# A change to a kernel

A Trainium2 kernel in Tile for eight cores. Each change is traced through the code before it is run; then its result is given, and at the end why.

## The inputs

From the reference program:

~~~python
D_MODEL = 2048
BATCH = 1
SEQ = 256
DEPTH = 1
GRID_W = 64
NA_HEADS = 8
NA_HEAD_DIM = 128
NA_WIN_ROWS = 8
NA_WIN_COLS = 16
NA_WIDTH = NA_HEADS * NA_HEAD_DIM
MLA_HEADS = 8
MLA_Q_RANK = 512
MLA_KV_RANK = 512
MLA_NOPE_DIM = 128
MLA_ROPE_DIM = 64
MLA_V_DIM = 128
MLA_QK_DIM = MLA_NOPE_DIM + MLA_ROPE_DIM
MLA_WIDTH = MLA_HEADS * MLA_V_DIM
ROPE_THETA = 10000.0
Q_BLOCK = 128
D_FF = 5632
PL_DIM = 256
NORM_EPS = 1e-6
NEG_INF = -1e30
IN_SIZES = (NA_WIDTH, NA_WIDTH, NA_WIDTH, MLA_Q_RANK, MLA_KV_RANK, MLA_ROPE_DIM, D_MODEL, D_MODEL)
N_IN = NA_WIDTH * 3 + MLA_Q_RANK + MLA_KV_RANK + MLA_ROPE_DIM + 2 * D_MODEL
kernel_name = "hybrid_na2d_mla_macaron_encoder"
_first_inputs = setup_float32
_narrow_inputs = setup_float32
~~~

The reference program's inputs, by name, type and shape, before any split over the cores:

~~~text
x: bfloat16 [1, 256, 2048]
p: bfloat16 [1, 1, 256, 256]
ffn1_norm: bfloat16 [1, 2048]
ffn1_w_gate: bfloat16 [1, 2048, 5632]
ffn1_w_up: bfloat16 [1, 2048, 5632]
ffn1_w_down: bfloat16 [1, 5632, 2048]
mix_norm: bfloat16 [1, 2048]
w_in: bfloat16 [1, 2048, 8256]
q_a_norm: bfloat16 [1, 512]
w_uq: bfloat16 [1, 512, 1536]
kv_a_norm: bfloat16 [1, 512]
w_ukv: bfloat16 [1, 512, 2048]
na_rpb: bfloat16 [1, 8, 15, 31]
w_branch_a: bfloat16 [1, 1024, 2048]
w_branch_b: bfloat16 [1, 1024, 2048]
w_out: bfloat16 [1, 2048, 2048]
ffn2_norm: bfloat16 [1, 2048]
ffn2_w_gate: bfloat16 [1, 2048, 5632]
ffn2_w_up: bfloat16 [1, 2048, 5632]
ffn2_w_down: bfloat16 [1, 5632, 2048]
pl_norm: bfloat16 [1, 2048]
w_pl: bfloat16 [1, 256, 2048]
w_pl_gate: bfloat16 [1, 2048, 2048]
final_norm: bfloat16 [2048]
~~~

## The kernel

This version passes the check below. Parts that the changes do not touch are left out, as marked.

~~~python
import ml_dtypes
import numpy as np
import concourse.bass as bass
from concourse import mybir
BF = mybir.dt.bfloat16
F16 = mybir.dt.float16
F32 = mybir.dt.float32
ALU = mybir.AluOpType
ACTF = mybir.ActivationFunctionType
AX = mybir.AxisListType
S8 = ("core_a", "core_b", "hbm")
EPS = 1e-6
D = 2048
def input_shard_spec():
    c3 = (None, None, S8)
    return {
        "ffn1_w_gate": c3, "ffn1_w_up": c3, "ffn1_w_down": c3,
        "ffn2_w_gate": c3, "ffn2_w_up": c3, "ffn2_w_down": c3,
        "mix_norm": (None, S8), "ffn2_norm": (None, S8), "pl_norm": (None, S8),
        "final_norm": (S8,),
        "w_uq": c3, "w_ukv": c3, "na_rpb": (None, S8, None, None),
        "w_branch_a": c3, "w_branch_b": c3, "w_out": c3,
        "w_pl": c3, "w_pl_gate": c3,
    }
# ... lines 25 to 29 left out
    tab = np.concatenate([cos, cos, -sin, sin], 0)
# ... lines 31 to 37 left out
def kernel(tc, ins, outs):
    nc = tc.nc
    E = mybir.EngineType
# ... lines 41 to 43 left out
    scr = nc.dram_tensor("toep", [64, 896], BF)
    glat_d = nc.dram_tensor("glat", [1024], BF)
    with tc.sbuf_pool(name="w", bufs=1) as wp, tc.sbuf_pool(name="a", bufs=1) as ap, \
            tc.sbuf_pool(name="t", bufs=2) as tp, tc.psum_pool(name="ps", bufs=8) as pp:
        def psum(shape, dt=F32):
            return pp.tile(shape, dt, tag="ps", name="ps")
        HG = [ap.tile([128, 8, 256], F16, name=f"HG{j}") for j in range(6)]
        XA = ap.tile([128, 2, 8, 2, 128], F16, name="XA")
        XB = ap.tile([128, 2, 8, 2, 128], F16, name="XB")
        LAT = ap.tile([128, 2, 8, 128], F16, name="LAT")
        OAB = ap.tile([128, 2, 8, 256], F16, name="OAB")
        OA, OB = OAB[:, 0], OAB[:, 1]
        FIN = [HG[t][:].bitcast(BF) for t in range(2)]
        SM = {n: ap.tile([128, 9], F32, name=f"SM{n}") for n in ("m0", "m1", "l0", "l1", "f0", "f1", "p0", "p1", "o0", "o1")}
        shared = [h[:] for h in HG] + [XA[:], XB[:], LAT[:], OAB[:]] + [s[:, 0:8] for s in SM.values()]
        identf = ap.tile([128, 128], F32, name="identf")
        identb = ap.tile([128, 128], BF, name="identb")
        identh = ap.tile([128, 128], F16, name="identh")
        tabs = ap.tile([128, 448], F32, name="tabs")
        selh = ap.tile([128, 128], F16, name="selh")
        ones2k = ap.tile([128, 1], BF, name="ones2k")
        ones512 = ap.tile([128, 1], BF, name="ones512")
        mhalf = ap.tile([128, 2], F32, name="mhalf")
        gall = ap.tile([32, 128], BF, name="gall")
        gT = ap.tile([128, 32], F32, name="gT")
        xtok = OAB[:].rearrange("p a b c -> p a (b c)").bitcast(BF)
        h1 = ap.tile([128, 2, 256], F32, name="h1")
        h3tok = None
        pT = ap.tile([128, 2, 256], BF, name="pT")
        gfb = ap.tile([128, 256], BF, name="gfb")
        bias = ap.tile([128, 2, 256], F32, name="bias")
        W = [wp.tile([128, 16, 1408], BF, name=f"W{i}", tag="W") for i in range(1)]
        wd = [wp.tile([128, 40, 256], BF, name="wd", tag="wd")]
        wd5 = [wp.tile([128, 4, 256], BF, name="wd5", tag="wd5")]
        wq = wp.tile([128, 16, 4, 128], BF, name="wq")
        wkr = wp.tile([128, 16, 128], BF, name="wkr")
        wga = wp.tile([128, 16, 2, 256], BF, name="wga", tag="wga")
        wuq = wp.tile([128, 4, 256], BF, name="wuq")
        wukv = wp.tile([128, 4, 256], BF, name="wukv")
        wpl = wp.tile([128, 2, 256], BF, name="wpl")
        def kp(name):
            return ins[name][0].rearrange("(k p) n -> p k n", p=128)
        with tc.manual_schedule(engines={E.PE, E.Activation, E.DVE, E.Pool, E.SP}):
          with tc.collective(replica_groups=[list(range(8))], shared_outs=shared, sems=36) as cc:
            nsem = [0]
            def bcast(dst, src, pat):
                sem = cc.sems[nsem[0]]
                nsem[0] += 1
                inc = cc.remote_dma_broadcast_einops(dst, src, remote_sem=sem, repeat=pat)
                return sem, inc, dst
            def arrive(tok):
                sem, inc, dst = tok
                cc.wait_inc(sem, inc, acquire=[dst])
            sp, act = nc.sync, nc.scalar
            flight = []
            SYNC = mybir.DependencyInfo(mybir.DependencyClass.Sync, mybir.DependencyReason.DATA)
            def ld(out, in_, lim=1000000):
                i = sp.dma_start(out=out, in_=in_)
                nb = 2 * int(np.prod(out.shape))
                tot = nb
                for p, b in reversed(flight):
                    tot += b
                    if tot > lim:
                        tc.add_manual_dep(i.ins, p.ins.name, SYNC, reason="bound the load queue")
                        break
                flight.append((i, nb))
# ... lines 110 to 112 left out
            warm = ap.tile([128, 256], BF, name="warm")
# ... lines 114 to 118 left out
            def ldw1(k):
                ld(W1[:, k:k + 2, 0:384], G1[:, k:k + 2, 0:384], 1600000)
                ld(W1[:, k:k + 2, 768:1152], U1[:, k:k + 2, 0:384], 1600000)
            def ldx(g):
                ld(xtok[:, :, g * 512:(g + 1) * 512], x2[:, :, g * 512:(g + 1) * 512], 1600000)
# ... lines 124 to 134 left out
            sp.dma_start(out=glat_d[0:512], in_=ins["q_a_norm"][0])
            sp.dma_start(out=glat_d[512:1024], in_=ins["kv_a_norm"][0])
            early = ap.tile([128, 2560], BF, name="early", tag="sgates")
            pad = early[0:64, 0:896].rearrange("p (a b) -> p a b", a=7)
# ... lines 139 to 143 left out
            nc.gpsimd.memset(early[0:64, 0:896], 0.0)
            sp.dma_start(out=pad[:, :, 48:79], in_=ins["na_rpb"][0, 0, 4:11, :].unsqueeze(0).broadcast_to([64, 7, 31]))
            for k in range(0, 16, 4):
                ld(W1[:, k:k + 4, 384:704], G1[:, k:k + 4, 384:704])
                ld(W1[:, k:k + 4, 1152:1408], U1[:, k:k + 4, 384:640])
                ld(W1[:, k:k + 4, 704:768], U1[:, k:k + 4, 640:704])
            act.dma_start(out=gall[16:18, :], in_=ins["mix_norm"][0].rearrange("(k p) -> k p", p=128))
            act.dma_start(out=gall[18:20, :], in_=ins["ffn2_norm"][0].rearrange("(k p) -> k p", p=128))
            act.dma_start(out=gall[20:22, :], in_=ins["pl_norm"][0].rearrange("(k p) -> k p", p=128))
            act.dma_start(out=tabs[:], in_=tabs_d[:, :])
            tab, mask = tabs[:, 0:256], tabs[:, 384:448]
            xo = early[:, 1024:1536].rearrange("p (a b) -> p a b", a=2)
            sp.dma_start(out=xo, in_=x2[:, :, bass.ds(pid * 256, 256)])
            sp.dma_start(out=gall[22:23, :], in_=glat_d[bass.ds(pid * 128, 128)].unsqueeze(0))
            sp.dma_start(out=scr[:, :], in_=early[0:64, 0:896])
            def load_down(wdt, wd5t, name):
                src = ins[name][0].rearrange("(r q) n -> q r n", q=704)
                for j in range(5):
                    for r in range(0, 8, 4):
                        ld(wdt[:, j * 8 + r:j * 8 + r + 4, :], src[j * 128:(j + 1) * 128, r:r + 4, :])
                ld(wd5t[0:64], src[640:704, 0::2, :])
                ld(wd5t[64:128], src[640:704, 1::2, :])
            load_down(wd[0], wd5[0], "ffn1_w_down")
            toep = early[:, 1536:2048].rearrange("p (a b) -> p a b", a=2)
            for t in range(2):
                for b in range(2):
                    r = 2 * t + b
                    src = bass.AP(scr[:, :].tensor, (3 - r) * 128 + 63, [[895, 64], [128, 4], [1, 64]])
                    sp.dma_start(out=toep[64 * b:64 * b + 64, t, :].rearrange("p (i k) -> p i k", i=4), in_=src)
            ptok = early[:, 2048:2560].rearrange("p (a b) -> p a b", a=2)
            sp.dma_start(out=ptok, in_=ins["p"][0, 0].rearrange("(t p) d -> p t d", p=128))
            WI = kp("w_in")
            for j in (3, 0, 1, 2):
                for k in range(0, 16, 8):
                    ld(wq[:, k:k + 8, j, :], WI[:, k:k + 8, bass.ds(pid * 128 + j * 1024, 128)])
                if j == 3:
                    ld(wkr[:, :, 0:64], WI[:, :, 4096:4160])
                    ld(wkr[:, :, 64:96], WI[:, :, 4128:4160])
                    ld(wkr[:, :, 96:128], WI[:, :, 4096:4128])
            for j in range(2):
                for k in range(0, 16, 4):
                    ld(wga[:, k:k + 4, j, :], WI[:, k:k + 4, bass.ds(pid * 256 + 4160 + j * 2048, 256)])
                if j == 0:
                    UQ = kp("w_uq")
                    ld(wuq[:, :, 0:192], UQ)
                    ld(wuq[:, :, 192:224], UQ[:, :, 160:192])
                    ld(wuq[:, :, 224:256], UQ[:, :, 128:160])
                    ld(wukv[:], kp("w_ukv"))
            ld(wpl[:], kp("w_pl"))
            sp.dma_start(out=gfb[:], in_=ins["final_norm"][:].unsqueeze(0).broadcast_to([128, 256]))
            def mm(ps, lhsT, rhs, start, stop):
                nc.tensor.matmul(ps, lhsT, rhs, start=start, stop=stop)
            def rstd_col(dst, ms, n):
                nc.gpsimd.tensor_tensor(dst, ms, mhalf[:, 0:n], op=ALU.pow)
            def bc2(ap2, n=2):
                return ap2.unsqueeze(1).broadcast_to([ap2.shape[0], n, ap2.shape[1]])
            def row_bcast(RBdst, rc_cols):
                n = len(rc_cols)
                ps = psum([128, n * 128])
                for j, c in enumerate(rc_cols):
                    mm(ps[:, j * 128:(j + 1) * 128], c.broadcast_to([128, 128]), identf[:], True, True)
                nc.vector.tensor_copy(RBdst, ps[:])
            nc.vector.tensor_copy(identf[:], identb[:])
# ... lines 207 to 210 left out
            ssx = ap.tile([128, 2, 4], F32, name="ssx")
# ... lines 212 to 232 left out
            rcx = ap.tile([128, 2], F32, name="rcx")
            RBx = ap.tile([128, 256], F32, name="RBx", tag="RBxf")
            def gcol(j):
                return j * 128
            def ucol(j):
                return 768 + j * 128
            def evac_piece(ps, RB, h, off=0, n=256):
                tm = tp.tile([128, 2, 256], F32, name="tm", tag="f2k")
                nc.vector.tensor_tensor(tm[:, :, 0:n], ps, bc2(RB), op=ALU.mult)
                sg = tp.tile([128, 256], F32, name="sg", tag="f1k", bufs=5)
                nc.scalar.activation(sg[:, 0:n], tm[:, 0, 0:n], ACTF.Silu)
                nc.vector.tensor_tensor(h[:, off:off + n], sg[:, 0:n], tm[:, 1, 0:n], op=ALU.mult)
            def evac_half(ps, RB, h):
                tm = tp.tile([128, 2, 256], F32, name="tm", tag="f2k")
                nc.vector.tensor_tensor(tm[:, 0, :], ps, RB, op=ALU.mult)
                sg = tp.tile([128, 256], F32, name="sg", tag="f1k", bufs=5)
                nc.scalar.activation(sg[64:128, :], tm[0:64, 0, :], ACTF.Silu)
                nc.vector.tensor_tensor(h[64:128, :], sg[64:128, :], tm[64:128, 0, :], op=ALU.mult)
            def send_piece(j, h, dt):
                d = HG[j][:] if dt == F16 else HG[j][:].bitcast(dt)
                if j < 5:
                    return bcast(d, h[:], "R p f -> S p R f")
                return bcast(d[0:64], h[64:128, :], "R p f -> S p R f")
            def down(ps, wdt, wd5t, dt, js, t, first, last):
                for j in js:
                    v = HG[j][:] if dt == F16 else HG[j][:].bitcast(dt)
                    for r in range(8 if j < 5 else 4):
                        for m in range(2):
                            w = wdt[:, j * 8 + r, m * 128:(m + 1) * 128] if j < 5 else wd5t[:, r, m * 128:(m + 1) * 128]
                            rr = r if j < 5 else 2 * r
                            mm(ps[:, m, :], w, v[:, rr, t * 128:(t + 1) * 128],
                               first and j == js[0] and r == 0 and m == 0,
                               last and j == js[-1] and r == (7 if j < 5 else 3) and m == 1)
            def fold_half(dt):
                d = HG[5][:] if dt == F16 else HG[5][:].bitcast(dt)
                nc.vector.tensor_copy(d[64:128, 0::2, :], d[0:64, 1::2, :])
            pcs = [psum([128, 2, 256]) for _ in range(3)]
            for k in range(16):
# ... lines 271 to 276 left out
                if k == 9:
                    msx = ap.tile([128, 2], F32, name="msx")
# ... lines 279 to 283 left out
            nc.vector.tensor_copy(identh[:], identf[:])
            nc.scalar.copy(selh[:], tabs[:, 256:384])
            toks = {}
            for j in range(3):
                h = tp.tile([128, 256], F16, name="hp", bufs=3)
                evac_piece(pcs[j][:], RBx[:], h)
                toks[j] = send_piece(j, h, F16)
            for j in (3, 4):
                ps = psum([128, 2, 256])
                for k in range(16):
                    for s in range(2):
                        c = (gcol(j), ucol(j))[s]
                        mm(ps[:, s, :], W1[:, k, c:c + 128], xg[:, k, :], k == 0 and s == 0, k == 15 and s == 1)
                h = tp.tile([128, 256], F16, name="hp", bufs=3)
                evac_piece(ps[:], RBx[:], h)
                toks[j] = send_piece(j, h, F16)
            ps = psum([128, 256])
            for k in range(16):
                mm(ps[:], W1[:, k, 640:768], xg[:, k, :], k == 0, k == 15)
            h = tp.tile([128, 256], F16, name="hp", bufs=3)
            evac_half(ps[:], RBx[:], h)
            toks[5] = send_piece(5, h, F16)
            pso = psum([128, 2, 256], BF)
            for t in range(2):
                for b in range(2):
                    nc.tensor.transpose(pso[:, b, t * 128:(t + 1) * 128], xo[:, t, b * 128:(b + 1) * 128], identb[:])
            psl = psum([128, 32], BF)
            nc.tensor.transpose(psl[:, 0:23], gall[0:23, :], identb[0:23, 0:23])
            nc.scalar.copy(h1[:], pso[:])
            nc.scalar.copy(gT[:, 16:23], psl[:, 16:23])
            psp = psum([128, 2, 256], BF)
            for t in range(2):
                for b in range(2):
                    nc.tensor.transpose(psp[:, b, t * 128:(t + 1) * 128], ptok[:, t, b * 128:(b + 1) * 128], identb[:])
            nc.scalar.copy(pT[:], psp[:])
            def update_send(ps, t, scale, gcol0, dt, dst, smname):
                ts = slice(t * 128, (t + 1) * 128)
                nc.vector.scalar_tensor_tensor(h1[:, :, ts], ps, scale, h1[:, :, ts], op0=ALU.mult, op1=ALU.add)
                hs = tp.tile([128, 2, 128], dt, name="hs")
                nc.scalar.activation(hs[:, 0, :], h1[:, 0, ts], ACTF.Copy, scale=gT[:, gcol0:gcol0 + 1])
                nc.vector.tensor_scalar(hs[:, 1, :], h1[:, 1, ts], gT[:, gcol0 + 1:gcol0 + 2], None, op0=ALU.mult)
                d = dst[:, t] if dt == F16 else dst[:, t].bitcast(dt)
                tk = bcast(d, hs[:], "R p b f -> S p R b f")
                sq = tp.tile([128, 2, 128], BF, name="sq")
                nc.scalar.activation(sq[:], h1[:, :, ts], ACTF.Square)
                return tk, (sq, smname)
            def rowsum(pk):
                sq, smname = pk
                ps = psum([128, 1])
                for b in range(2):
                    mm(ps[:, 0:1], sq[:, b, :], ones2k[:], b == 0, b == 1)
                sc = tp.tile([128, 1], F32, name="sc", bufs=4)
                nc.scalar.copy(sc[:], ps[:, 0:1])
                return bcast(SM[smname][:, 0:8].unsqueeze(2), sc[:], "R p f -> S p R f")
            def rstd_of(smname, dst):
                ms = tp.tile([128, 1], F32, name="ms", bufs=4)
                nc.vector.tensor_reduce(ms[:], SM[smname][:], axis=AX.X, op=ALU.add)
                rstd_col(dst, ms[:], 1)
            psd = [psum([128, 2, 128]) for _ in range(2)]
            for j in (0, 1, 2):
                arrive(toks[j])
            down(psd[0][:], wd[0], wd5[0], F16, [0, 1, 2], 0, True, False)
            down(psd[1][:], wd[0], wd5[0], F16, [0, 1], 1, True, False)
            for j in (3, 4, 5):
                arrive(toks[j])
            fold_half(F16)
            down(psd[0][:], wd[0], wd5[0], F16, [3, 4, 5], 0, False, True)
            tkA, pkA = update_send(psd[0][:], 0, 0.5, 16, F16, XA, "m0")
            down(psd[1][:], wd[0], wd5[0], F16, [2], 1, False, False)
            smA = rowsum(pkA)
            down(psd[1][:], wd[0], wd5[0], F16, [3, 4, 5], 1, False, True)
            tkB, pkB = update_send(psd[1][:], 1, 0.5, 16, F16, XA, "m1")
            W2 = wp.tile([128, 16, 1408], BF, name="W2", tag="W")
            G2, U2 = kp("ffn2_w_gate"), kp("ffn2_w_up")
            for k in range(0, 16):
                ld(W2[:, k, 0:704], G2[:, k, :])
                ld(W2[:, k, 768:1408], U2[:, k, 0:640])
            for k in range(0, 16, 8):
                ld(W2[:, k:k + 8, 704:768], U2[:, k:k + 8, 640:704])
            wmid = wp.tile([128, 40, 256], BF, name="wmid", tag="wd")
            wba, wbb, wo = wmid[:, 0:8, :], wmid[:, 8:16, :], wmid[:, 16:32, :]
            for k in (0, 4):
                ld(wba[:, k:k + 4, :], kp("w_branch_a")[:, k:k + 4, :])
            for k in (0, 4):
                ld(wbb[:, k:k + 4, :], kp("w_branch_b")[:, k:k + 4, :])
            for k in range(0, 16, 4):
                ld(wo[:, k:k + 4, :], kp("w_out")[:, k:k + 4, :])
            nc.scalar.preload_act_table(ACTF.Exp)
            def xk(buf, t, k, dt=F16):
                v = buf[:, t, k // 2, k % 2, :]
                return v if dt == F16 else v.bitcast(dt)
            def proj(ps, wfn, t):
                for k in range(16):
                    mm(ps, wfn(k), xk(XA, t, k), k == 0, k == 15)
            RBm = ap.tile([128, 256], F32, name="RBm")
            rcm = ap.tile([128, 2], F32, name="rcm")
            wl = lambda k: wq[:, k, 3, :]
            wkrf = lambda k: wkr[:, k, :]
            wqf = lambda k: wq[:, k, 0, :]
            wkf = lambda k: wq[:, k, 1, :]
            ps_lat = [None, None]
# ... lines 385 to 387 left out
            krc = ap.tile([128, 256], F16, name="krc")
            tkL = [None, None]
            pkL = [None, None]
            def lat_evac(t):
                ts = slice(t * 128, (t + 1) * 128)
                lg = tp.tile([128, 128], F16, name="lg")
                nc.vector.scalar_tensor_tensor(lg[:], ps_lat[t][:], gT[:, 22:23], RBm[:, ts], op0=ALU.mult, op1=ALU.mult)
                tkL[t] = bcast(LAT[:, t], lg[:], "R p f -> S p R f")
                lt = tp.tile([128, 128], F32, name="lt", tag="f1k", bufs=5)
                nc.vector.tensor_tensor(lt[:], ps_lat[t][:], RBm[:, ts], op=ALU.mult)
                sq = tp.tile([128, 128], BF, name="sql")
                nc.scalar.activation(sq[:], lt[:], ACTF.Square)
                pkL[t] = sq
                kr0 = tp.tile([128, 128], F32, name="kr0", tag="f1k", bufs=5)
                nc.vector.tensor_tensor(kr0[:], ps_kr[t][:], tab[:, ts], op=ALU.mult)
                nc.vector.tensor_tensor(krc[:, ts], kr0[:], RBm[:, ts], op=ALU.mult)
            def lat_rowsum(t):
                ps = psum([128, 1])
                mm(ps[:, 0:1], pkL[t][:], ones512[:], True, True)
                sc = tp.tile([128, 1], F32, name="sc", bufs=4)
                nc.scalar.copy(sc[:], ps[:, 0:1])
                return bcast(SM[f"l{t}"][:, 0:8].unsqueeze(2), sc[:], "R p f -> S p R f")
            qT = ap.tile([128, 256], F16, name="qT")
            kT = ap.tile([128, 256], F16, name="kT")
            ps_v = psum([128, 2, 128])
            vA = ap.tile([128, 2, 128], F16, name="vA")
            def vproj(t):
                for k in range(16):
                    mm(ps_v[:, t, :], xk(XA, t, k), wq[:, k, 2, :], k == 0, k == 15)
                nc.scalar.activation(vA[:, t, :], ps_v[:, t, :], ACTF.Copy, scale=rcm[:, t:t + 1])
            def qk_evac(t):
                ts = slice(t * 128, (t + 1) * 128)
                nc.vector.tensor_tensor(qT[:, ts], ps_q[t][:, 0, :], RBm[:, ts], op=ALU.mult)
                nc.vector.tensor_tensor(kT[:, ts], ps_q[t][:, 1, :], RBm[:, ts], op=ALU.mult)
            arrive(tkA)
            ps_lat[0] = psum([128, 128]); proj(ps_lat[0][:], wl, 0)
            smB = rowsum(pkB)
            ps_kr[0] = psum([128, 128]); proj(ps_kr[0][:], wkrf, 0)
            arrive(smA)
            rstd_of("m0", rcm[:, 0:1])
            ps_q[0] = psum([128, 2, 128]); proj(ps_q[0][:, 0, :], wqf, 0)
            row_bcast(RBm[:, 0:128], [rcm[:, 0:1]])
            lat_evac(0)
            proj(ps_q[0][:, 1, :], wkf, 0)
            qk_evac(0)
            arrive(smB)
            rstd_of("m1", rcm[:, 1:2])
            smL0 = lat_rowsum(0)
            arrive(tkB)
            ps_lat[1] = psum([128, 128]); proj(ps_lat[1][:], wl, 1)
            row_bcast(RBm[:, 128:256], [rcm[:, 1:2]])
            ps_kr[1] = psum([128, 128]); proj(ps_kr[1][:], wkrf, 1)
            lat_evac(1)
            ps_q[1] = psum([128, 2, 128]); proj(ps_q[1][:, 0, :], wqf, 1)
            smL1 = lat_rowsum(1)
            proj(ps_q[1][:, 1, :], wkf, 1)
            qk_evac(1)
            vproj(0)
            vproj(1)
            sg = ap.tile([128, 4, 256], F32, name="sgates", tag="sgates")
            gps = {}
            def gate(i, ks=range(16)):
                s, m = i // 2, i % 2
                if i not in gps:
                    gps[i] = psum([128, 256])
                ps = gps[i]
                for k in ks:
                    mm(ps[:], wga[:, k, s, m * 128:(m + 1) * 128], XA[:, :, k // 2, k % 2, :], k == 0, k == 15)
                if 15 in ks:
                    nc.vector.tensor_tensor(sg[:, i, :], ps[:], RBm[:], op=ALU.mult)
            def softmax(ps, t, scale, use_bias):
                nm = tp.tile([128, 1], F32, name="nm", bufs=4)
                ssum = tp.tile([128, 1], F32, name="ssum", bufs=4)
                pe = tp.tile([128, 256], F32, name="pe", tag="f1k", bufs=5)
                if use_bias:
                    sc = tp.tile([128, 256], F32, name="scb", tag="f1k", bufs=5)
# ... lines 464 to 471 left out
                ph = tp.tile([128, 256], F16, name="ph", bufs=4)
                nc.vector.tensor_scalar(ph[:], pe[:], ssum[:], None, op0=ALU.mult)
                return ph
            def attn_tr(phs):
                psT = psum([128, 2, 256], F16)
                for t in range(2):
                    for kt in range(2):
                        nc.tensor.transpose(psT[:, kt, t * 128:(t + 1) * 128], phs[t][:, kt * 128:(kt + 1) * 128], identh[:])
                pt = tp.tile([128, 2, 256], F16, name="pt")
                nc.vector.tensor_copy(pt[:], psT[:])
                return pt
            def attn_pv(pt, v, dst):
                pso = psum([128, 256])
                for kt in range(2):
                    mm(pso[:], v[:, kt, :], pt[:, kt, :], kt == 0, kt == 1)
                oh = tp.tile([128, 256], F16, name="oh")
                nc.vector.tensor_copy(oh[:], pso[:])
                return bcast(dst, oh[:], "R p f -> S p R f")
            sc_na = 128.0 ** -0.5
            sc_ml = 192.0 ** -0.5
            nc.vector.tensor_tensor(bias[:].rearrange("p t (i k) -> p (t i) k", k=64),
                                    toep.rearrange("p t (i k) -> p (t i) k", k=64), bc2(mask, 8), op=ALU.add)
            pss = psum([128, 2, 256])
            for t in range(2):
                mm(pss[:, t, :], qT[:, t * 128:(t + 1) * 128], kT[:], True, True)
            psk = psum([128, 256])
            mm(psk[:], selh[:], krc[:], True, True)
            krr = ap.tile([128, 256], F16, name="krr")
            nc.scalar.copy(krr[:], psk[:])
# ... lines 501 to 506 left out
            msl = ap.tile([128, 4], F32, name="msl")
            rcl = ap.tile([128, 4], F32, name="rcl")
# ... lines 509 to 514 left out
            RBl = ap.tile([128, 2, 256], F32, name="RBl")
# ... lines 516 to 528 left out
            qn = ap.tile([128, 256], F16, name="qn")
            qr = ap.tile([128, 256], F16, name="qr")
            kn = ap.tile([128, 256], F16, name="kn")
            vB = ap.tile([128, 2, 128], F16, name="vB")
            nc.vector.tensor_tensor(qn[:], ps_u[:, 0, :], RBl[:, 0, :], op=ALU.mult)
            nc.vector.tensor_tensor(kn[:], ps_kn[:], RBl[:, 1, :], op=ALU.mult)
            qr0 = tp.tile([128, 256], F32, name="qr0", tag="f1k", bufs=5)
# ... lines 536 to 543 left out
            for t in range(2):
                mm(psm[:, t, :], qn[:, t * 128:(t + 1) * 128], kn[:], True, False)
                mm(psm[:, t, :], qr[:, t * 128:(t + 1) * 128], krr[:], False, True)
            phB = [softmax(psm[:, t, :], t, sc_ml, False) for t in range(2)]
            nc.scalar.preload_act_table(ACTF.Sigmoid)
# ... lines 549 to 551 left out
            gate(3, range(0, 8))
            tkOB = attn_pv(ptB, vB, OB)
            gate(3, range(8, 16))
            nc.scalar.activation(sg[:, 3, :], sg[:, 3, :], ACTF.Sigmoid)
            nc.scalar.preload_act_table(ACTF.Silu)
            arrive(tkOA)
            psA = psum([128, 2, 256])
            for m in range(2):
                for r in range(8):
                    mm(psA[:, m, :], wba[:, r, m * 128:(m + 1) * 128], OA[:, r, :], r == 0, r == 7)
            t1 = ap.tile([128, 2, 256], F32, name="t1", tag="t1")
            nc.vector.tensor_tensor(t1[:], psA[:], sg[:, 0:2, :], op=ALU.mult)
            arrive(tkOB)
            tkM = [None, None]
            for t in range(2):
                ts = slice(t * 128, (t + 1) * 128)
                psB = psum([128, 2, 128])
                for m in range(2):
                    for r in range(8):
                        mm(psB[:, m, :], wbb[:, r, m * 128:(m + 1) * 128], OB[:, r, ts], r == 0, r == 7)
                t2 = tp.tile([128, 2, 128], F32, name="t2", tag="f1k", bufs=5)
                nc.vector.tensor_tensor(t2[:], psB[:], sg[:, 2:4, ts], op=ALU.mult)
                mg = tp.tile([128, 2, 128], F16, name="mg")
                nc.vector.tensor_tensor(mg[:], t2[:], t1[:, :, ts], op=ALU.add)
                tkM[t] = bcast(XB[:, t], mg[:], "R p b f -> S p R b f")
            wd2 = wp.tile([128, 40, 256], BF, name="wd2", tag="wd")
            wd52 = wp.tile([128, 4, 256], BF, name="wd52", tag="wd5")
            load_down(wd2, wd52, "ffn2_w_down")
            wplg = wp.tile([128, 16, 256], BF, name="wplg", tag="wga")
            for k in range(0, 16, 8):
                ld(wplg[:, k:k + 8, :], kp("w_pl_gate")[:, k:k + 8, :])
            tkH = [None, None]
            pkH = [None, None]
            smF = [None, None]
            for t in range(2):
                arrive(tkM[t])
                psw = psum([128, 2, 128])
                for m in range(2):
                    for k in range(16):
                        mm(psw[:, m, :], wo[:, k, m * 128:(m + 1) * 128], xk(XB, t, k), k == 0, k == 15)
                    if t == 1 and m == 0:
                        smF[0] = rowsum(pkH[0])
                tkH[t], pkH[t] = update_send(psw[:], t, 1.0, 18, BF, XA, f"f{t}")
            smF[1] = rowsum(pkH[1])
            RBf = ap.tile([128, 256], F32, name="RBf", tag="RBxf")
            rcf = ap.tile([128, 2], F32, name="rcf")
            h0 = tp.tile([128, 256], BF, name="hp", bufs=3)
            toks = {}
            def ffn2_rb(t):
                ts = slice(t * 128, (t + 1) * 128)
                arrive(smF[t])
                rstd_of(f"f{t}", rcf[:, t:t + 1])
                row_bcast(RBf[:, ts], [rcf[:, t:t + 1]])
                evac_piece(ps0[t][:], RBf[:, ts], h0, t * 128, 128)
            ps0 = [None, None]
            for t in range(2):
                arrive(tkH[t])
                ps0[t] = psum([128, 2, 128])
                for s in range(2):
# ... lines 611 to 613 left out
                    if t == 1 and s == 0:
                        ffn2_rb(0)
            xa2 = lambda k: XA[:, :, k // 2, k % 2, :].bitcast(BF)
            for j in (1, 2, 3, 4):
                ps = psum([128, 2, 256])
                for s in range(2):
                    c = (gcol(j), ucol(j))[s]
                    for k in range(16):
                        mm(ps[:, s, :], W2[:, k, c:c + 128], xa2(k), k == 0, k == 15)
                    if j == 1 and s == 0:
                        ffn2_rb(1)
                        toks[0] = send_piece(0, h0, BF)
                h = tp.tile([128, 256], BF, name="hp", bufs=3)
                evac_piece(ps[:], RBf[:], h)
                toks[j] = send_piece(j, h, BF)
            ps = psum([128, 256])
            for k in range(16):
                mm(ps[:], W2[:, k, 640:768], xa2(k), k == 0, k == 15)
            h = tp.tile([128, 256], BF, name="hp", bufs=3)
            evac_half(ps[:], RBf[:], h)
            toks[5] = send_piece(5, h, BF)
            nc.scalar.preload_act_table(ACTF.Sigmoid)
            psd = [psum([128, 2, 128]) for _ in range(2)]
            for j in (0, 1, 2, 3):
                arrive(toks[j])
            down(psd[0][:], wd2, wd52, BF, [0, 1, 2, 3], 0, True, False)
            down(psd[1][:], wd2, wd52, BF, [0, 1], 1, True, False)
            for j in (4, 5):
                arrive(toks[j])
            fold_half(BF)
            down(psd[0][:], wd2, wd52, BF, [4, 5], 0, False, True)
# ... lines 645 to 653 left out
            h3tok = ap.tile([128, 2, 256], F32, name="h3tok", tag="t1")
            plv = ap.tile([128, 2, 256], F32, name="plv", tag="sgates")
            rcp = ap.tile([128, 2], F32, name="rcp")
            tkF = [None, None]
            tkS = [None, None]
            def to_tok(t):
                ts = slice(t * 128, (t + 1) * 128)
                pst = psum([128, 256])
                for b in range(2):
                    nc.tensor.transpose(pst[:, b * 128:(b + 1) * 128], h1[:, b, ts], identf[:])
                nc.vector.tensor_copy(h3tok[:, t, :], pst[:])
                ps = psum([128, 256])
                for b in range(2):
                    mm(ps[:], pT[:, b, ts], wpl[:, b, :], b == 0, b == 1)
                nc.scalar.copy(plv[:, t, :], ps[:])
            for t in range(2):
# ... lines 670 to 677 left out
                if t == 0:
                    to_tok(0)
                arrive(smP[t])
                rstd_of(f"p{t}", rcp[:, t:t + 1])
                sgp = tp.tile([128, 256], F32, name="sgp", tag="f1k", bufs=5)
                nc.scalar.activation(sgp[:], ps[:], ACTF.Sigmoid, scale=rcp[:, t:t + 1])
                h4 = tp.tile([128, 256], F32, name="h4", tag="f1k", bufs=5)
                nc.vector.tensor_tensor(h4[:], sgp[:], plv[:, t, :], op=ALU.mult)
                nc.vector.tensor_tensor(h4[:], h4[:], h3tok[:, t, :], op=ALU.add)
                fs = tp.tile([128, 256], BF, name="fs")
                so = tp.tile([128, 1], F32, name="so")
                sqf = tp.tile([128, 256], F32, name="sqf", tag="f1k", bufs=5)
                nc.scalar.activation(sqf[:], h4[:], ACTF.Square, scale=D ** -0.5, accum_out=so[:])
                nc.vector.tensor_tensor(fs[:], h4[:], gfb[:], op=ALU.mult)
                tkF[t] = bcast(FIN[t], fs[:], "R p f -> S p R f")
                tkS[t] = bcast(SM[f"o{t}"][:, 0:8].unsqueeze(2), so[:], "R p f -> S p R f")
            for t in range(2):
                arrive(tkS[t])
                rf = tp.tile([128, 1], F32, name="rf")
                rstd_of(f"o{t}", rf[:])
                arrive(tkF[t])
                ot = XA[:, t].rearrange("p r b c -> p r (b c)").bitcast(BF)
                nc.vector.tensor_scalar(ot[:, 0:5, :], FIN[t][:, 0:5, :], rf[:], None, op0=ALU.mult)
# ... lines 701 to 704 left out
~~~

## The check

Each version is built for the chip and then run in the instruction-level simulator with its race detector on. The run must end, and the outputs must be finite and agree with the reference within bounds. A version can fail by a data race, a semaphore race, a deadlock, NaN or inf, wrong values, a read of memory that it has not written, or a refusal by the build. The simulator fills memory that was never written with NaN and refuses most reads of bytes that still belong to an earlier tile. Tile gives a tile its slot at its first write; tiles of one tag take their slots in the order in which the code first writes them, while other ready work may be reordered; a deadlock over slots is found when the kernel is built.

## Change 1, to the kernel above

~~~diff
--- before.py
+++ after.py
@@ -72,7 +72,7 @@
         pT = ap.tile([128, 2, 256], BF, name="pT")
         gfb = ap.tile([128, 256], BF, name="gfb")
         bias = ap.tile([128, 2, 256], F32, name="bias")
-        W = [wp.tile([128, 16, 1408], BF, name=f"W{i}", tag="W") for i in range(1)]
+        W = [wp.tile([128, 16, 1472], BF, name=f"W{i}", tag="W") for i in range(1)]
         wd = [wp.tile([128, 40, 256], BF, name="wd", tag="wd")]
         wd5 = [wp.tile([128, 4, 256], BF, name="wd5", tag="wd5")]
         wq = wp.tile([128, 16, 4, 128], BF, name="wq")
@@ -145,8 +145,7 @@
             sp.dma_start(out=pad[:, :, 48:79], in_=ins["na_rpb"][0, 0, 4:11, :].unsqueeze(0).broadcast_to([64, 7, 31]))
             for k in range(0, 16, 4):
                 ld(W1[:, k:k + 4, 384:704], G1[:, k:k + 4, 384:704])
-                ld(W1[:, k:k + 4, 1152:1408], U1[:, k:k + 4, 384:640])
-                ld(W1[:, k:k + 4, 704:768], U1[:, k:k + 4, 640:704])
+                ld(W1[:, k:k + 4, 1152:1472], U1[:, k:k + 4, 384:704])
             act.dma_start(out=gall[16:18, :], in_=ins["mix_norm"][0].rearrange("(k p) -> k p", p=128))
             act.dma_start(out=gall[18:20, :], in_=ins["ffn2_norm"][0].rearrange("(k p) -> k p", p=128))
             act.dma_start(out=gall[20:22, :], in_=ins["pl_norm"][0].rearrange("(k p) -> k p", p=128))
@@ -165,32 +164,24 @@
                 ld(wd5t[64:128], src[640:704, 1::2, :])
             load_down(wd[0], wd5[0], "ffn1_w_down")
             toep = early[:, 1536:2048].rearrange("p (a b) -> p a b", a=2)
-            for t in range(2):
-                for b in range(2):
-                    r = 2 * t + b
-                    src = bass.AP(scr[:, :].tensor, (3 - r) * 128 + 63, [[895, 64], [128, 4], [1, 64]])
-                    sp.dma_start(out=toep[64 * b:64 * b + 64, t, :].rearrange("p (i k) -> p i k", i=4), in_=src)
             ptok = early[:, 2048:2560].rearrange("p (a b) -> p a b", a=2)
-            sp.dma_start(out=ptok, in_=ins["p"][0, 0].rearrange("(t p) d -> p t d", p=128))
+            def ld_toep(r):
+                t, b = r // 2, r % 2
+                src = bass.AP(scr[:, :].tensor, (3 - r) * 128 + 63, [[895, 64], [128, 4], [1, 64]])
+                sp.dma_start(out=toep[64 * b:64 * b + 64, t, :].rearrange("p (i k) -> p i k", i=4), in_=src)
             WI = kp("w_in")
             for j in (3, 0, 1, 2):
                 for k in range(0, 16, 8):
                     ld(wq[:, k:k + 8, j, :], WI[:, k:k + 8, bass.ds(pid * 128 + j * 1024, 128)])
-                if j == 3:
+                ld_toep(3 - j)
+                if j == 0:
                     ld(wkr[:, :, 0:64], WI[:, :, 4096:4160])
-                    ld(wkr[:, :, 64:96], WI[:, :, 4128:4160])
-                    ld(wkr[:, :, 96:128], WI[:, :, 4096:4128])
+            sp.dma_start(out=ptok, in_=ins["p"][0, 0].rearrange("(t p) d -> p t d", p=128))
+            ld(wuq[:, :, 0:192], kp("w_uq"))
+            ld(wukv[:], kp("w_ukv"))
             for j in range(2):
                 for k in range(0, 16, 4):
                     ld(wga[:, k:k + 4, j, :], WI[:, k:k + 4, bass.ds(pid * 256 + 4160 + j * 2048, 256)])
-                if j == 0:
-                    UQ = kp("w_uq")
-                    ld(wuq[:, :, 0:192], UQ)
-                    ld(wuq[:, :, 192:224], UQ[:, :, 160:192])
-                    ld(wuq[:, :, 224:256], UQ[:, :, 128:160])
-                    ld(wukv[:], kp("w_ukv"))
-            ld(wpl[:], kp("w_pl"))
-            sp.dma_start(out=gfb[:], in_=ins["final_norm"][:].unsqueeze(0).broadcast_to([128, 256]))
             def mm(ps, lhsT, rhs, start, stop):
                 nc.tensor.matmul(ps, lhsT, rhs, start=start, stop=stop)
             def rstd_col(dst, ms, n):
@@ -285,7 +276,7 @@
             nc.scalar.copy(selh[:], tabs[:, 256:384])
             toks = {}
             for j in range(3):
-                h = tp.tile([128, 256], F16, name="hp", bufs=3)
+                h = tp.tile([128, 256], F16, name="hp", tag="b512", bufs=6)
                 evac_piece(pcs[j][:], RBx[:], h)
                 toks[j] = send_piece(j, h, F16)
             for j in (3, 4):
@@ -294,13 +285,14 @@
                     for s in range(2):
                         c = (gcol(j), ucol(j))[s]
                         mm(ps[:, s, :], W1[:, k, c:c + 128], xg[:, k, :], k == 0 and s == 0, k == 15 and s == 1)
-                h = tp.tile([128, 256], F16, name="hp", bufs=3)
+                h = tp.tile([128, 256], F16, name="hp", tag="b512", bufs=6)
                 evac_piece(ps[:], RBx[:], h)
                 toks[j] = send_piece(j, h, F16)
+            nc.vector.tensor_copy(W1[:, :, 704:768], W1[:, :, 1408:1472])
             ps = psum([128, 256])
             for k in range(16):
                 mm(ps[:], W1[:, k, 640:768], xg[:, k, :], k == 0, k == 15)
-            h = tp.tile([128, 256], F16, name="hp", bufs=3)
+            h = tp.tile([128, 256], F16, name="hp", tag="b512", bufs=6)
             evac_half(ps[:], RBx[:], h)
             toks[5] = send_piece(5, h, F16)
             pso = psum([128, 2, 256], BF)
@@ -311,15 +303,10 @@
             nc.tensor.transpose(psl[:, 0:23], gall[0:23, :], identb[0:23, 0:23])
             nc.scalar.copy(h1[:], pso[:])
             nc.scalar.copy(gT[:, 16:23], psl[:, 16:23])
-            psp = psum([128, 2, 256], BF)
-            for t in range(2):
-                for b in range(2):
-                    nc.tensor.transpose(psp[:, b, t * 128:(t + 1) * 128], ptok[:, t, b * 128:(b + 1) * 128], identb[:])
-            nc.scalar.copy(pT[:], psp[:])
             def update_send(ps, t, scale, gcol0, dt, dst, smname):
                 ts = slice(t * 128, (t + 1) * 128)
                 nc.vector.scalar_tensor_tensor(h1[:, :, ts], ps, scale, h1[:, :, ts], op0=ALU.mult, op1=ALU.add)
-                hs = tp.tile([128, 2, 128], dt, name="hs")
+                hs = tp.tile([128, 2, 128], dt, name="hs", tag="b512", bufs=6)
                 nc.scalar.activation(hs[:, 0, :], h1[:, 0, ts], ACTF.Copy, scale=gT[:, gcol0:gcol0 + 1])
                 nc.vector.tensor_scalar(hs[:, 1, :], h1[:, 1, ts], gT[:, gcol0 + 1:gcol0 + 2], None, op0=ALU.mult)
                 d = dst[:, t] if dt == F16 else dst[:, t].bitcast(dt)
@@ -353,13 +340,8 @@
             smA = rowsum(pkA)
             down(psd[1][:], wd[0], wd5[0], F16, [3, 4, 5], 1, False, True)
             tkB, pkB = update_send(psd[1][:], 1, 0.5, 16, F16, XA, "m1")
-            W2 = wp.tile([128, 16, 1408], BF, name="W2", tag="W")
+            W2 = wp.tile([128, 16, 1472], BF, name="W2", tag="W")
             G2, U2 = kp("ffn2_w_gate"), kp("ffn2_w_up")
-            for k in range(0, 16):
-                ld(W2[:, k, 0:704], G2[:, k, :])
-                ld(W2[:, k, 768:1408], U2[:, k, 0:640])
-            for k in range(0, 16, 8):
-                ld(W2[:, k:k + 8, 704:768], U2[:, k:k + 8, 640:704])
             wmid = wp.tile([128, 40, 256], BF, name="wmid", tag="wd")
             wba, wbb, wo = wmid[:, 0:8, :], wmid[:, 8:16, :], wmid[:, 16:32, :]
             for k in (0, 4):
@@ -368,6 +350,14 @@
                 ld(wbb[:, k:k + 4, :], kp("w_branch_b")[:, k:k + 4, :])
             for k in range(0, 16, 4):
                 ld(wo[:, k:k + 4, :], kp("w_out")[:, k:k + 4, :])
+            for k in range(0, 16, 4):
+                ld(W2[:, k:k + 4, 0:256], G2[:, k:k + 4, 0:256])
+                ld(W2[:, k:k + 4, 768:1024], U2[:, k:k + 4, 0:256])
+            for k in range(0, 16, 2):
+                ld(W2[:, k:k + 2, 256:704], G2[:, k:k + 2, 256:704])
+                ld(W2[:, k:k + 2, 1024:1472], U2[:, k:k + 2, 256:704])
+            ld(wpl[:], kp("w_pl"))
+            sp.dma_start(out=gfb[:], in_=ins["final_norm"][:].unsqueeze(0).broadcast_to([128, 256]))
             nc.scalar.preload_act_table(ACTF.Exp)
             def xk(buf, t, k, dt=F16):
                 v = buf[:, t, k // 2, k % 2, :]
@@ -398,9 +388,6 @@
                 sq = tp.tile([128, 128], BF, name="sql")
                 nc.scalar.activation(sq[:], lt[:], ACTF.Square)
                 pkL[t] = sq
-                kr0 = tp.tile([128, 128], F32, name="kr0", tag="f1k", bufs=5)
-                nc.vector.tensor_tensor(kr0[:], ps_kr[t][:], tab[:, ts], op=ALU.mult)
-                nc.vector.tensor_tensor(krc[:, ts], kr0[:], RBm[:, ts], op=ALU.mult)
             def lat_rowsum(t):
                 ps = psum([128, 1])
                 mm(ps[:, 0:1], pkL[t][:], ones512[:], True, True)
@@ -422,29 +409,42 @@
             arrive(tkA)
             ps_lat[0] = psum([128, 128]); proj(ps_lat[0][:], wl, 0)
             smB = rowsum(pkB)
-            ps_kr[0] = psum([128, 128]); proj(ps_kr[0][:], wkrf, 0)
+            ps_q[0] = psum([128, 2, 128]); proj(ps_q[0][:, 0, :], wqf, 0)
             arrive(smA)
             rstd_of("m0", rcm[:, 0:1])
-            ps_q[0] = psum([128, 2, 128]); proj(ps_q[0][:, 0, :], wqf, 0)
+            proj(ps_q[0][:, 1, :], wkf, 0)
             row_bcast(RBm[:, 0:128], [rcm[:, 0:1]])
             lat_evac(0)
-            proj(ps_q[0][:, 1, :], wkf, 0)
+            arrive(tkB)
+            ps_lat[1] = psum([128, 128]); proj(ps_lat[1][:], wl, 1)
+            smL0 = lat_rowsum(0)
             qk_evac(0)
             arrive(smB)
             rstd_of("m1", rcm[:, 1:2])
-            smL0 = lat_rowsum(0)
-            arrive(tkB)
-            ps_lat[1] = psum([128, 128]); proj(ps_lat[1][:], wl, 1)
+            ps_q[1] = psum([128, 2, 128]); proj(ps_q[1][:, 0, :], wqf, 1)
             row_bcast(RBm[:, 128:256], [rcm[:, 1:2]])
-            ps_kr[1] = psum([128, 128]); proj(ps_kr[1][:], wkrf, 1)
             lat_evac(1)
-            ps_q[1] = psum([128, 2, 128]); proj(ps_q[1][:, 0, :], wqf, 1)
-            smL1 = lat_rowsum(1)
             proj(ps_q[1][:, 1, :], wkf, 1)
             qk_evac(1)
+            smL1 = lat_rowsum(1)
+            nc.vector.tensor_copy(wkr[:, :, 64:96], wkr[:, :, 32:64])
+            nc.vector.tensor_copy(wkr[:, :, 96:128], wkr[:, :, 0:32])
+            ps_krr = psum([128, 256])
+            for k in range(16):
+                mm(ps_krr[:], wkrf(k), XA[:, :, k // 2, k % 2, :], k == 0, k == 15)
+            krc0 = tp.tile([128, 256], F32, name="krc0", tag="f1k", bufs=5)
+            nc.vector.tensor_tensor(krc0[:], ps_krr[:], tab, op=ALU.mult)
+            nc.vector.tensor_tensor(krc[:], krc0[:], RBm[:], op=ALU.mult)
             vproj(0)
             vproj(1)
+            psp = psum([128, 2, 256], BF)
+            for t in range(2):
+                for b in range(2):
+                    nc.tensor.transpose(psp[:, b, t * 128:(t + 1) * 128], ptok[:, t, b * 128:(b + 1) * 128], identb[:])
+            nc.scalar.copy(pT[:], psp[:])
             sg = ap.tile([128, 4, 256], F32, name="sgates", tag="sgates")
+            nc.vector.tensor_copy(wuq[:, :, 192:224], wuq[:, :, 160:192])
+            nc.vector.tensor_copy(wuq[:, :, 224:256], wuq[:, :, 128:160])
             gps = {}
             def gate(i, ks=range(16)):
                 s, m = i // 2, i % 2
@@ -484,7 +484,7 @@
                 pso = psum([128, 256])
                 for kt in range(2):
                     mm(pso[:], v[:, kt, :], pt[:, kt, :], kt == 0, kt == 1)
-                oh = tp.tile([128, 256], F16, name="oh")
+                oh = tp.tile([128, 256], F16, name="oh", tag="b512", bufs=6)
                 nc.vector.tensor_copy(oh[:], pso[:])
                 return bcast(dst, oh[:], "R p f -> S p R f")
             sc_na = 128.0 ** -0.5
@@ -571,7 +571,7 @@
                         mm(psB[:, m, :], wbb[:, r, m * 128:(m + 1) * 128], OB[:, r, ts], r == 0, r == 7)
                 t2 = tp.tile([128, 2, 128], F32, name="t2", tag="f1k", bufs=5)
                 nc.vector.tensor_tensor(t2[:], psB[:], sg[:, 2:4, ts], op=ALU.mult)
-                mg = tp.tile([128, 2, 128], F16, name="mg")
+                mg = tp.tile([128, 2, 128], F16, name="mg", tag="b512", bufs=6)
                 nc.vector.tensor_tensor(mg[:], t2[:], t1[:, :, ts], op=ALU.add)
                 tkM[t] = bcast(XB[:, t], mg[:], "R p b f -> S p R b f")
             wd2 = wp.tile([128, 40, 256], BF, name="wd2", tag="wd")
@@ -595,7 +595,7 @@
             smF[1] = rowsum(pkH[1])
             RBf = ap.tile([128, 256], F32, name="RBf", tag="RBxf")
             rcf = ap.tile([128, 2], F32, name="rcf")
-            h0 = tp.tile([128, 256], BF, name="hp", bufs=3)
+            h0 = ap.tile([128, 256], BF, name="h0")
             toks = {}
             def ffn2_rb(t):
                 ts = slice(t * 128, (t + 1) * 128)
@@ -623,13 +623,14 @@
                     if j == 1 and s == 0:
                         ffn2_rb(1)
                         toks[0] = send_piece(0, h0, BF)
-                h = tp.tile([128, 256], BF, name="hp", bufs=3)
+                h = tp.tile([128, 256], BF, name="hp", tag="b512", bufs=6)
                 evac_piece(ps[:], RBf[:], h)
                 toks[j] = send_piece(j, h, BF)
+            nc.vector.tensor_copy(W2[:, :, 704:768], W2[:, :, 1408:1472])
             ps = psum([128, 256])
             for k in range(16):
                 mm(ps[:], W2[:, k, 640:768], xa2(k), k == 0, k == 15)
-            h = tp.tile([128, 256], BF, name="hp", bufs=3)
+            h = tp.tile([128, 256], BF, name="hp", tag="b512", bufs=6)
             evac_half(ps[:], RBf[:], h)
             toks[5] = send_piece(5, h, BF)
             nc.scalar.preload_act_table(ACTF.Sigmoid)
@@ -684,7 +685,7 @@
                 h4 = tp.tile([128, 256], F32, name="h4", tag="f1k", bufs=5)
                 nc.vector.tensor_tensor(h4[:], sgp[:], plv[:, t, :], op=ALU.mult)
                 nc.vector.tensor_tensor(h4[:], h4[:], h3tok[:, t, :], op=ALU.add)
-                fs = tp.tile([128, 256], BF, name="fs")
+                fs = tp.tile([128, 256], BF, name="fs", tag="b512", bufs=6)
                 so = tp.tile([128, 1], F32, name="so")
                 sqf = tp.tile([128, 256], F32, name="sqf", tag="f1k", bufs=5)
                 nc.scalar.activation(sqf[:], h4[:], ACTF.Square, scale=D ** -0.5, accum_out=so[:])
~~~

### Trace

1. Hunks in order, without judgement.
 - W becomes [128,16,1472], tag "W".
 - W1 loads put U columns 384:704 at 1152:1472; the load into 704:768 goes.
 - toep loads become `ld_toep(r)` inside the wq loop. ptok, wkr and wuq loads move or shrink; wpl and gfb leave this place.
 - hp, hs, oh, mg and fs go to tag "b512", bufs=6; h0 becomes an `ap` tile.
 - A DVE copy W1 1408:1472 → 704:768 precedes piece 5, and the same is done in W2.
 - The psp transposes move after vproj.
 - wmid loads now precede the W2 loads, which are regrouped; wpl and gfb follow.
 - The kr work leaves `lat_evac` and becomes one 256-wide group, ps_krr. The projection order changes.
 - DVE copies fill wkr 64:128 and wuq 192:256.

2. Does SBUF still fit? Per partition, W grows by 16·64·2 = 2048 B. The old tags held hp 3·512, hs 2·512, oh 2·512, mg 2·512 and fs 2·512, together 5632 B. The new tag holds 6·512 = 3072 B and h0 adds 512 B, together 3584 B. The change is 2048 + 3584 − 5632 = 0. krc0 is 1024 B, as is t2 in the same f1k tag. The sum closes with no growth.

3. Are W1's columns right? Up column c lies at 768+c. `ldw1` covers U 0:384 at 768:1152; the new load puts U 384:704 at 1152:1472. U 640:704 is therefore at 1408:1472, exactly what the copy moves to 704:768. G 640:704 is at 640:704. For j=4, gcol gives 512:640 and ucol gives 1280:1408, so no earlier piece reads 704:768 or 1408:1472. Piece 5 reads `W1[:, k, 640:768]` after the copy. W1's definition is in the left-out lines.
 Could the copy stall in a cycle? On DVE it sits after evac_piece(4) and before evac_half, and it needs only loads. Its source and destination are disjoint in each k row, so the two-port mode cannot overwrite unread source. The Trainium skill's Vector page warns of exactly such partial overlap; 1408:1472 and 704:768 never meet.

4. W2: loads for k in steps of 4 give G 0:256 → 0:256 and U 0:256 → 768:1024. Steps of 2 give G 256:704 → 256:704 and U 256:704 → 1024:1472. First trip k=0:2, middle 8:10, last 14:16; all rows are filled. The copy stands after the j=4 piece and before the 640:768 reads, and writes 704:768 first. Piece 0's matmuls are partly left out, but columns 0:128 and 768:896 are loaded.

5. Does SP order deadlock? wmid shares "wd" with the FFN1 down weights, so its first load waits for `down(psd[1][:], ..., [3, 4, 5], ...)`. That work needs the sends toks[0..5], all traced earlier. W2 then waits for W1's last readers, the piece-5 matmuls and the DVE copy, also earlier. Each wait points to earlier code, and wpl and gfb merely queue behind. wd2 waits for wmid's last reader, the `wo` matmuls, which come later in the text than its loads. Is that a cycle? The `wo` product reads XB, sent by mg before these loads, while the loads traced after wd2 on SP serve only FFN2 and later. W2, wpl and gfb stand before wd2 in the text, so nothing `wo` needs is queued as a load behind it, and this part of the order is unaltered.

6. toep: j runs 3,0,1,2, so `ld_toep(3 - j)` runs r = 0,3,2,1. Each of four blocks is written once. For r=0 the largest source element is 447+63·895+3·128+63 = 57279, below 64·896 = 57344. The scr write is traced earlier, and the bias operation reads toep later.

7. Does ptok outlive its slot? It lies in `early`, tag "sgates". sg takes that slot at its first write, inside `gate`. The PE transposes of ptok are traced before `sg = ap.tile(...)`, and bias reads toep before the first visible gate call. The release covers both. pT is written by the scalar copy and first read in `to_tok`; the move leaves no reader before it.

8. wkr: 0:64 holds WI 4096:4160. The old 64:96 was WI 4128:4160, now wkr 32:64; the old 96:128 was 4096:4128, now wkr 0:32. Both match. The copies precede the only `wkrf` matmuls now left, the ps_krr loop.
 wuq: UQ has 192 columns per core; 192:224 ← 160:192 and 224:256 ← 128:160 match the old loads. The consumers of wuq are left out, but the visible text places ps_u, and LAT's later arrivals, after the copies. All copies are bf16 SBUF to SBUF, legal on DVE.

9. ps_krr [128,256] F32 is 1024 B, within one bank, one group with start at k=0 and stop at k=15. Its moving operand spans both t halves of XA. arrive(tkA) and arrive(tkB) both stand earlier. krc0 = ps_krr·tab, with tab 256 wide, and krc multiplies by full RBm, whose halves are written by two row_bcast calls above. One PSUM input per DVE operation is used, as the skill's PSUM page requires. krc is read by the selh matmul afterwards, whole.

10. New projection order on PE: lat0, rowsum B, q0, k0, row_bcast, lat1, rowsum L0, q1, row_bcast, k1, rowsum L1, ps_krr. Does rowsum L0 find pkL[0]? lat_evac(0) precedes it. Does lat_evac(1) have its scale? rstd_of("m1") and the second row_bcast precede it. qk_evac(0) follows k0's stop. In ps_q[t], group 0 ends with k=15 before group 1 starts, so clearing the bank's bits harms no open sum.
 Slots: at most ps_lat, ps_q, a row_bcast bank and a rowsum bank per half overlap, and each is freed by a DVE or ACT reader traced before eight further tiles are taken. For example, ps_q[0] is freed by qk_evac(0) before ps_q[1] is first written.

11. Semaphores: each bcast takes a new `cc.sems[nsem[0]]`, and the number of calls is unchanged. arrive(tkB) moves before arrive(smB), but both sends are traced earlier, so no core waits on a send that lies behind that wait.

12. b512: six h tiles fill the slots in FFN1; hs A, the seventh, is first written by ACT and needs the first h's broadcast read finished. oh, mg, the later hs, hp and fs repeat the pattern. Each has a broadcast as its last reader, traced right after its writes. h0, with two separated write halves, is outside the rotation, so it cannot pin a slot. evac_half writes only h[64:128], and the send reads only h[64:128]. Every tile is 512 B whichever dtype.

13. Forecast: no fault is found. The riskiest new access is the 1408:1472 copy feeding the 640:768 reads, closed by the load `U1[:, k:k + 4, 384:704]` into 1152:1472. The left-out consumers leave a small doubt.

Verdict before the run: it passes the check (chance of passing: 87 in 100).

### Result

The version passed the check.

## Why change 1 passed

A near version deadlocked:

~~~text
concourse.bass_interp.DeadlockException: Deadlock detected!
Tile sgates_1035 (needed by I-1083, InstTensorTensor from kernel.py::452) is waiting for a slot of tag 'sgates' (without tag= or offset=, a tile's tag is its name) of pool 'a' (bufs=1); all of that tag's slots are held by early_185.
Tile wd2_1316 (needed by I-1318, InstDMACopy from kernel.py::101) is waiting for a slot of tag 'wd' of pool 'w' (bufs=1); all of that tag's slots are held by wmid_786.
If the tiles on a line above must be live at the same time, raise bufs= for their tag or give some of them another tag.
[cut]
~~~

From that version to this one:

~~~diff
--- before.py
+++ after.py
@@ -438,4 +438,9 @@
             vproj(0)
             vproj(1)
+            psp = psum([128, 2, 256], BF)
+            for t in range(2):
+                for b in range(2):
+                    nc.tensor.transpose(psp[:, b, t * 128:(t + 1) * 128], ptok[:, t, b * 128:(b + 1) * 128], identb[:])
+            nc.scalar.copy(pT[:], psp[:])
             sg = ap.tile([128, 4, 256], F32, name="sgates", tag="sgates")
             nc.vector.tensor_copy(wuq[:, :, 192:224], wuq[:, :, 160:192])
@@ -548,9 +553,4 @@
             tkOB = attn_pv(ptB, vB, OB)
             gate(3, range(8, 16))
-            psp = psum([128, 2, 256], BF)
-            for t in range(2):
-                for b in range(2):
-                    nc.tensor.transpose(psp[:, b, t * 128:(t + 1) * 128], ptok[:, t, b * 128:(b + 1) * 128], identb[:])
-            nc.scalar.copy(pT[:], psp[:])
             nc.scalar.activation(sg[:, 3, :], sg[:, 3, :], ACTF.Sigmoid)
             nc.scalar.preload_act_table(ACTF.Silu)
~~~

The place most likely to break was the slot of tag "sgates". In pool `a` (bufs=1) `early` and `sg` share it. `ptok` and `toep` are views of `early`, so `sg` cannot be first written until the ptok transposes and the bias add have read them. That first write is `nc.vector.tensor_tensor(sg[:, i, :], ps[:], RBm[:], op=ALU.mult)` in `gate`.

In the passing version the four `psp` transposes stand right after `vproj(1)`, ahead of every gate call, and `toep` is read by the bias add, also ahead of them.

The near version put the transposes behind `gate(3, range(8, 16))`. Its message names the pair: `sgates_1035`, needed by I-1083, an InstTensorTensor, waits for the slot held by `early_185`. DVE stops there, and since the build deadlocks, PE must meet work that needs later DVE results before it reaches the transposes. Which PE instruction stops is not shown, because the message is cut and the earlier gate calls are in left-out lines; the attention work is likely. The second line, `wd2_1316` held out by `wmid_786`, is likely a consequence: the `wbb` and `wo` matmuls stand behind the same stop.

That a slot is taken at first write is in the stated check. That it frees only after the holder's last access is read from the message, in which `early_185` still holds the slot while the moved transposes are its only readers behind the gate calls. In the kernel before the change, `psp` stood before the FFN1 down product.

The trace in hindsight. The forecast was right. Step 7 decided it: the ptok transposes are traced before the first write of `sg`, so `early` can be released.

Step 10, "ps_q[0] is freed by qk_evac(0) before ps_q[1] is first written": false as an order. `qk_evac(0)` is only traced first; with eight banks the q1 matmuls need not wait for it.

Step 13 names as riskiest "the 1408:1472 copy"; the near version shows the "sgates" slot was the place that broke.

The recounts in steps 2 to 4 and 6 hold (net 0 bytes; 57279 below 57344). Steps 3 and 4 lean partly on left-out lines (W1's definition, FFN2 piece 0), as does step 8 (wuq's consumers). The pass settles those doubts for the simulator; no chip run is shown.

To carry over. When a block that reads a view of a tile is moved, find the next tile of the same tag with bufs=1 and check that the moved reads can still be reached, on their own engine, without results that stand behind that next tile's first write.
